# A change to a kernel

A Trainium2 kernel in raw Bass. Each change is traced through the code before it is run; then its result is given, and at the end why.

## The inputs

From the reference program:

~~~python
D_MODEL = 1024
BATCH = 1
SEQ = 512
DEPTH = 2
N_EVEN = (DEPTH + 1) // 2
N_ODD = DEPTH // 2
NORM_EPS = 1e-6
SSD_HEAD_DIM = 64
SSD_HEADS = 16
SSD_GROUPS = 2
SSD_HEADS_PER_GROUP = SSD_HEADS // SSD_GROUPS
SSD_STATE = 128
SSD_CHUNK = 128
CONV_WIDTH = 4
D_SSM = SSD_HEADS * SSD_HEAD_DIM
CONV_DIM = D_SSM + 2 * SSD_GROUPS * SSD_STATE
GLA_HEADS = 4
GLA_KEY_DIM = D_MODEL // 2
GLA_VAL_DIM = D_MODEL
GLA_HEAD_K = GLA_KEY_DIM // GLA_HEADS
GLA_HEAD_V = GLA_VAL_DIM // GLA_HEADS
GLA_GATE_RANK = 16
GLA_GATE_NORM = 16.0
GLA_CHUNK = 64
IN_SIZES = (D_SSM, CONV_DIM, SSD_HEADS, GLA_KEY_DIM, GLA_KEY_DIM, GLA_VAL_DIM, GLA_VAL_DIM, GLA_GATE_RANK)
IN_COLS = sum(IN_SIZES)
MIX_WIDTH = D_SSM + GLA_VAL_DIM
MLA_HEADS = 16
MLA_NOPE = 64
MLA_ROPE = 32
MLA_V = 64
MLA_Q_RANK = 384
MLA_KV_RANK = 256
ROPE_THETA = 10000.0
ATTN_BLOCK = 128
FFN_HIDDEN = -(-(8 * D_MODEL) // (3 * 256)) * 256
DEPTH_2 = 1
HG_HEADS = 8
HG_DK = 128
HG_DV = 128
HG_CHUNK = 64
RET_HEADS = 4
def setup_inputs(seed=0):
    out = dict(first_inputs(seed))
    for name, value in second_inputs(seed + 1).items():
        if name != "x":
            out[name + "_2"] = value
    return out
def setup_inputs(seed=0):
    import zlib
    import numpy as np
    out = dict(_drawn_inputs(seed))
    spreads = {}
    factors = {'ssd_norm': 2.933,
     'gla_norm': 3.985,
     'mix_norm_odd': 5.926,
     'q_lora_norm': 8.0,
     'kv_lora_norm': 6.973,
     'q_nope_norm': 8.0,
     'q_rope_norm': 8.0,
     'k_nope_norm': 8.0,
     'k_rope_norm': 8.0,
     'norm_mix_w_2': 3.226,
     'hg_norm_w_2': 24.043,
     'norm_ffn_w_2': 27.424,
     'final_norm_w_2': 7.752}
    for name, (base, spread) in spreads.items():
        noise = np.random.default_rng([zlib.crc32(name.encode()), seed]).standard_normal(out[name].shape)
        drawn = base * np.exp(spread * noise) if base else spread * noise
        out[name] = jnp.asarray(drawn.astype(out[name].dtype))
    for name, factor in factors.items():
        out[name] = (out[name] * factor).astype(out[name].dtype)
    return out
~~~

## The kernel

This version passes the check below. Parts that the changes do not touch are left out, as marked.

~~~python
import math
from contextlib import ExitStack, nullcontext
import numpy as np
import concourse.bass as bass
from concourse import mybir
F32 = mybir.dt.float32
F32R = mybir.dt.float32r
I32 = mybir.dt.int32
U32 = mybir.dt.uint32
ALU = mybir.AluOpType
ACT = mybir.ActivationFunctionType
AX = mybir.AxisListType
P = 128
# ... lines 14 to 34 left out
        self.tally, self.engine, self.n = tally, engine, 0
# ... lines 36 to 41 left out
def const_table():
# ... lines 43 to 45 left out
    out = {"ident": eye, "ones": np.ones((P, P), f), "tri": (s[:, None] <= s[None, :]).astype(f)}
# ... lines 47 to 101 left out
class Core:
    def __init__(self, nc, ctx, dram):
# ... lines 104 to 112 left out
        self.basic = self.sb(ctx, "basic", [P, 3 * P])
# ... lines 114 to 116 left out
        self.ident = self.basic[:, 0:P]
        self.ones = self.basic[:, P:2 * P]
        self.tri = self.basic[:, 2 * P:3 * P]
        self.ps = ctx.enter_context(nc.psum_tensor("ps", [P, 8, T], F32))
# ... lines 121 to 183 left out
def start(c, block, x_dram, then, weight, sq):
    at = CONST_AT["ident"][0]
# ... lines 186 to 189 left out
    def _(sp):
# ... lines 191 to 193 left out
        for k in range(1, DT):
# ... lines 195 to 197 left out
            if k == 1:
                sp.dma_start(c.basic[:], c.dram["consts"][:, at:at + 3 * P]).then_inc(basic_loaded.sem, 16)
# ... lines 200 to 240 left out
def occupy(c, pe, bank, n):
    for _ in range(n):
        pe.matmul(c.ps[:, bank, 0:3 * P], c.ident, c.basic[:, 0:3 * P], start=True, stop=True)
# ... lines 244 to 254 left out
class Input:
# ... lines 256 to 297 left out
    def turn(self, pe):
        c = self.c
        pe.wait_ge(c.rstd_done.sem, c.rstd_done.at(1))
        for j in range(NCH):
            mm = pe.transpose(c.ps[:, RS, j * P:(j + 1) * P], c.r[:, j * P:(j + 1) * P], c.ident)
# ... lines 303 to 852 left out
CARRY = NCH - 1
OFF = [0, 512, 896, 1152]
WID = 1280
class StateSpace:
# ... lines 857 to 967 left out
    def tensor(self, pe, i):
        c = self.c
        if i == 1:
            pe.wait_ge(self.acum_made.sem, self.acum_made.at(1))
            for x, rows in enumerate((self.dt, self.acum)):
                for j in range(NCH):
                    at = x * P + j * 32
                    mm = pe.transpose(c.ps[:, 2, at:at + NH], rows[:, j * P:(j + 1) * P], c.ident[0:NH, 0:NH])
            mm.then_inc(self.acum_turned.sem, 1)
def ssd(c, z, xbc, state, then):
# ... lines 978 to 981 left out
    with ExitStack() as ctx:
# ... lines 983 to 985 left out
        Bt = c.sb(ctx, "b_rows", [P, NG, CARRY, P])
        S = c.sb(ctx, "state", [P, NG, CARRY, T])
# ... lines 988 to 995 left out
        with nc.Block() as block:
# ... lines 997 to 1003 left out
            def _(pe):
# ... lines 1005 to 1013 left out
                for g in range(NG):
                    for j in range(CARRY):
                        mm = pe.transpose(c.ps[:, 2 + g, j * P:(j + 1) * P], Bf(g, j), c.ident)
                    mm.then_inc(b_turned.sem, 1)
                for n in range(8):
# ... lines 1019 to 1021 left out
                    for q in range(4):
                        mm = pe.transpose(c.ps[:, 4 + n % 2, q * P:(q + 1) * P], xs(4 * f + q)[:, j * P:(j + 1) * P], c.ident)
                    mm.then_inc(x_turned.sem, 1)
                for n in range(2 * CARRY):
                    g, j = n // CARRY, n % CARRY
# ... lines 1027 to 1033 left out
                for k in range(DT):
# ... lines 1035 to 1053 left out
                    if k % 4 == 0:
                        pe.wait_ge(s_made.sem, s_made.at(CARRY * (g + 1)))
# ... lines 1056 to 1064 left out
            def _(act):
                for g in range(NG):
                    act.wait_ge(b_turned.sem, b_turned.at(g + 1))
                    act.copy(Bt[:, g, :, :], c.ps[:, 2 + g, 0:CARRY * P].rearrange("p (j n) -> p j n", j=CARRY)
# ... lines 1069 to 1090 left out
            def _(pool):
                pool.sem_inc(c.lo_done.sem, 2)
                for n in range(2 * CARRY):
                    g, j = n // CARRY, n % CARRY
# ... lines 1095 to 1107 left out
            def _(dve):
# ... lines 1109 to 1125 left out
                def states(n):
                    g, j = n // CARRY, n % CARRY
# ... lines 1128 to 1153 left out
                    keep_x(n)
                    weights(0, n)
                for n in range(4, 8):
                    keep_x(n)
                    if n > 4:
                        states(n - 5)
                for j in range(4):
                    weights(1, j)
                    if j < 3:
                        states(CARRY + j)
                pair(0)
                for k in range(1, DT):
                    pair(k)
                    join(k - 1)
                join(DT - 1)
                dve.wait_ge(added.sem, added.at(DT))
    c.started = (2, 1)
    c.spend(NG, cb_made, cb_kept, b_turned, b_kept, y_summed, y_log, y_rstd)
    c.spend(DT, y_squared)
    c.spend(2 * CARRY, left_made, s_summed, s_made)
    c.spend(2 * CARRY - NG, s_decayed)
    c.spend(DT, x_turned, x_kept, weights_made, inside, outside, carried_in, skipped, added, gated, z_made)
    state.close()
def silu_steps(c, x, n):
    return [lambda act, k=k: act.activation(x[:, k, :], x[:, k, :], ACT.Silu).then_inc(c.g_ready.sem, 1)
            for k in range(n)] + [lambda act: act.wait_ge(c.g_ready.sem, c.g_ready.at(n))]
def log_and_exp(act):
    act.preload_act_table_set(LOG_AND_EXP)
def scaled(c, x, n, factor):
    def program(dve):
        dve.tensor_scalar(x[:, 0:n, :], x[:, 0:n, :], factor, None, ALU.mult).then_inc(c.h_ready.sem, 1)
        dve.wait_ge(c.h_ready.sem, c.h_ready.at(1))
    return program
def forget_attention(c, q, k, F, v, out, gate, masks, masks_loaded, then):
    nc = c.nc
    H, LV, MASKED = 8, 7, 5
    BASE = (2, 6, 4)
    with ExitStack() as ctx:
        A = c.sb(ctx, "scores", [P, 4, T])
        G = c.sb(ctx, "gate_products", [P, 2, T])
        dec = c.sb(ctx, "chunk_decay", [P, H, NCH])
        kendT = c.sb(ctx, "kendT", [P, 2, CARRY * P])
        S = c.sb(ctx, "S", [P, 2, CARRY, P])
        sq = c.sb(ctx, "sq", [P, 2, T])
        tally = c.tally
        zeroed, diag_done, q_made, level_done, region_done = (
            tally("zeroed"), tally("diag_done"), tally("q_made"), tally("level_done"), tally("region_done"))
        moved, grown, kept, base_kept = tally("moved"), tally("grown"), tally("kept"), tally("base_kept")
        turned, turn_kept, s_summed, s_made = tally("turned"), tally("turn_kept"), tally("s_summed"), tally("s_made")
        summed, o_squared, o_free, o_summed, o_log, o_rstd, gated = (
            tally("summed"), tally("o_squared"), tally("o_free"), tally("o_summed"), tally("o_log"), tally("o_rstd"),
            tally("gated"))
        def level(h, l):
            return 2 * MASKED * (h // 2) + 2 * l + h % 2 + 1
        def region(h, l):
            return 4 * (h // 2) + 2 * (l - MASKED) + h % 2 + 1
        def move(h, l):
            return 2 * (2 * LV * (h // 2) + 2 * (l - 1) + h % 2 + 1)
        def growth(h, l):
            return 2 * LV * (h // 2) + 2 * (l - 1) + h % 2 + 1
        def products(h, w):
            if w == 1:
                return F(h)
            if w == P:
                return dec[:, h, :]
            at = T - 2 * T // w
            return G[:, h % 2, at:at + T // w]
        def cut(t, j):
            return t[:, j * P:(j + 1) * P]
        with nc.Block() as block:
            @block.sync
            def _(sp):
                for s, piece in enumerate(then):
                    sp.dma_start(c.ring[:, s * SLOT:s * SLOT + D], piece
                                 ).then_inc((c.slot0_loaded, c.slot1_loaded)[s].sem, 16)
            @block.tensor
            def _(pe):
                def diagonal(h):
                    if h >= 3:
                        pe.wait_ge(base_kept.sem, base_kept.at(h - 2))
# ... lines 1234 to 1241 stand in the diff
                        pe.wait_ge(moved.sem, moved.at(move(h, l)))
                    if l < MASKED:
                        n = level(h, l) - 1
                        if n >= 2:
                            pe.wait_ge(kept.sem, kept.at(n - 1))
                        for j in range(NCH):
                            mm = pe.matmul(cut(c.ps[:, n % 2, :], j), cut(k(h), j), cut(q(h), j), start=True, stop=True)
                        mm.then_inc(level_done.sem, 1)
                        return
                    for b in range(T // (2 * w)):
                        left, right = slice(2 * w * b, 2 * w * b + w), slice(2 * w * b + w, 2 * w * (b + 1))
                        rows = slice(2 * w * b % P, 2 * w * b % P + w)
                        mm = pe.matmul(c.ps[rows, BASE[h % 3], right], k(h)[:, left], q(h)[:, right], start=True, stop=True)
                    mm.then_inc(region_done.sem, 1)
                def turn(h):
                    pe.wait_ge(moved.sem, moved.at(move(h, LV)))
                    if h:
                        pe.wait_ge(turn_kept.sem, turn_kept.at(h))
                    for j in range(CARRY):
                        mm = pe.transpose(cut(c.ps[:, 3, :], j), cut(k(h), j), c.ident)
                    mm.then_inc(turned.sem, 1)
                def states(h):
                    pe.wait_ge(turn_kept.sem, turn_kept.at(h + 1))
                    if h >= 2:
                        pe.wait_ge(o_log.sem, o_log.at(h // 2 * 2))
                    if h % 2:
                        pe.wait_ge(s_made.sem, s_made.at(CARRY * h))
                    for j in range(CARRY):
                        mm = pe.matmul(cut(c.ps[:, 7, :], j), cut(kendT[:, h % 2, :], j), cut(v(j), h), start=True, stop=True)
                    mm.then_inc(s_summed.sem, 1)
                def outputs(h):
                    pe.wait_ge(base_kept.sem, base_kept.at(h + 1))
                    pe.wait_ge(s_made.sem, s_made.at(CARRY * (h + 1)))
                    if h:
                        pe.wait_ge(o_free.sem, o_free.at(h))
                    for j in range(NCH):
                        o = cut(c.ps[:, 5, :], j)
                        mm = pe.matmul(o, cut(v(j), h), cut(A[:, h % 4, :], j), start=True, stop=j == 0)
                        if j:
                            mm = pe.matmul(o, S[:, h % 2, j - 1, :], cut(q(h), j), start=False, stop=True)
                    mm.then_inc(summed.sem, 1)
                def sum_squares(h):
                    if h:
                        pe.wait_ge(o_log.sem, o_log.at(h))
                    pe.wait_ge(o_squared.sem, o_squared.at(h + 1))
                    pe.matmul(c.ps[:, 7, :], c.ones, sq[:, h % 2, :], start=True, stop=True).then_inc(o_summed.sem, 1)
                diagonal(0)
                diagonal(1)
                for a in range(0, H, 2):
                    for l in range(LV):
                        scores(a, l)
                        scores(a + 1, l)
                        if l == LV - 1 and a + 2 < H:
                            diagonal(a + 2)
                            diagonal(a + 3)
                        if a and l == 0:
                            turn(a - 2)
                            turn(a - 1)
                        if a and l in (1, 2):
                            states(a + l - 3)
                        if a and l in (3, 4):
                            outputs(a + l - 5)
                        if a and l in (5, 6):
                            sum_squares(a + l - 7)
                turn(H - 2)
                turn(H - 1)
                states(H - 2)
                states(H - 1)
                outputs(H - 2)
                outputs(H - 1)
                sum_squares(H - 2)
                sum_squares(H - 1)
            @block.scalar
            def _(act):
                def keep_turn(h):
                    act.wait_ge(turned.sem, turned.at(h + 1))
                    if h >= 2:
                        act.wait_ge(s_summed.sem, s_summed.at(h - 1))
                    act.copy(kendT[:, h % 2, :], c.ps[:, 3, 0:CARRY * P]).then_inc(turn_kept.sem, 1)
                def outputs(h):
# ... lines 1322 to 1342 left out
            def _(dve):
# ... lines 1344 to 1377 left out
                def masked(h, l, bank):
                    return dve.copy_predicated(A[:, h % 4, :].rearrange("p (n t) -> p n t", t=P),
                                               cut(masks, l).unsqueeze(1).broadcast_to([P, NCH, P]),
                                               c.ps[:, bank, :].rearrange("p (n t) -> p n t", t=P))
                def states(h):
# ... lines 1383 to 1385 left out
                    for j in range(CARRY):
                        n = CARRY * h + j
                        bank = cut(c.ps[:, 7, :], j)
# ... lines 1389 to 1408 left out
                dve.wait_ge(s_made.sem, s_made.at(CARRY * H))
# ... lines 1410 to 1427 left out
    c.spend(CARRY * H, s_made)
# ... lines 1429 to 1512 left out
def direct_attention(c, x, v, out, gate, then):
    nc = c.nc
    H, W = 4, 2 * P
    with ExitStack() as ctx:
        kendT = c.sb(ctx, "kendT", [P, 2, T])
        S = c.sb(ctx, "S", [P, 2, 3, W])
# ... lines 1519 to 1524 left out
        with nc.Block() as block:
# ... lines 1526 to 1531 left out
            def _(pe):
                def cut(t, j):
                    return t[:, j * P:(j + 1) * P]
# ... lines 1535 to 1545 left out
                def turn(h):
                    if h:
                        pe.wait_ge(turn_kept.sem, turn_kept.at(h))
                    for j in range(CARRY):
                        mm = pe.transpose(cut(c.ps[:, 2, :], j), cut(x.kend(h), j), c.ident)
                    mm.then_inc(turned.sem, 1)
                def states(h):
                    pe.wait_ge(turn_kept.sem, turn_kept.at(h + 1))
                    for j in range(CARRY):
                        n = CARRY * h + j
                        if n >= 2:
                            pe.wait_ge(s_made.sem, s_made.at(n - 1))
                        pe.matmul(c.ps[:, 3 + n % 2, 0:W], cut(kendT[:, h % 2, :], j), v(j)[:, h * W:(h + 1) * W],
                                  start=True, stop=True).then_inc(s_summed.sem, 1)
                def outputs(h):
                    pe.wait_ge(kept.sem, kept.at(2 * h + 2))
                    pe.wait_ge(s_made.sem, s_made.at(CARRY * (h + 1)))
                    if h:
                        pe.wait_ge(o_free.sem, o_free.at(2 * h))
                    for y in range(2):
                        for j in range(NCH):
                            o = cut(c.ps[:, 5 + y, :], j)
                            mm = pe.matmul(o, v(j)[:, h * W + y * P:h * W + (y + 1) * P], cut(x.A[:, h % 2, :], j),
                                           start=True, stop=j == 0)
                            if j:
                                mm = pe.matmul(o, S[:, h % 2, j - 1, y * P:(y + 1) * P], cut(x.qbegin(h), j),
# ... lines 1572 to 1593 left out
            def _(act):
                def keep_turn(h):
                    act.wait_ge(turned.sem, turned.at(h + 1))
                    if h >= 2:
                        act.wait_ge(s_summed.sem, s_summed.at(CARRY * (h - 1)))
                    act.copy(kendT[:, h % 2, 0:CARRY * P], c.ps[:, 2, 0:CARRY * P]).then_inc(turn_kept.sem, 1)
# ... lines 1600 to 1628 left out
            def _(dve):
# ... lines 1630 to 1640 left out
                def states(h):
                    for j in range(CARRY):
                        n = CARRY * h + j
# ... lines 1644 to 1658 left out
                dve.wait_ge(s_made.sem, s_made.at(CARRY * H))
# ... lines 1660 to 1672 left out
    c.spend(CARRY * H, s_summed, s_made)
# ... lines 1674 to 1956 left out
def latent_attention(c, then, q, oq, x_in, run):
# ... lines 1958 to 1965 left out
    with ExitStack() as ctx:
# ... lines 1967 to 2002 left out
        with nullcontext(run) as block:
# ... lines 2004 to 2047 left out
            def _(pe):
# ... lines 2049 to 2129 left out
                def turn(n):
# ... lines 2131 to 2138 left out
                    for j in range(i + 1):
                        mm = pe.transpose(c.ps[:, 3 + n % 2, j * P:(j + 1) * P], probs[n % 3][:, j * P:(j + 1) * P], c.ident)
# ... lines 2141 to 2150 left out
                def turn_out(k):
# ... lines 2152 to 2154 left out
                    for i in range(NCH):
                        mm = pe.transpose(c.ps[:, 7, i * P:(i + 1) * P], heads_out[k % 2][:, i, :], c.ident)
# ... lines 2157 to 2847 left out
def peer_stream(c, hh, hl, out):
    nc, d = c.nc, c.dram
    w = d["w_peer_q"]
    with ExitStack() as ctx:
# ... lines 2852 to 2929 left out
        with nc.Block() as block:
# ... lines 2931 to 3185 left out
            def _(pe):
# ... lines 3187 to 3210 left out
                def turn_x(g):
# ... lines 3212 to 3214 left out
                    for k in range(4):
                        mm = pe.transpose(c.ps[:, 4 + g % 2, k * P:(k + 1) * P], c.xT[:, half * 4 + k, t * P:(t + 1) * P],
                                          c.ident)
# ... lines 3218 to 3259 left out
                for x in range(3):
                    for t in range(1, NCH):
                        mm = pe.transpose(c.ps[:, 2 + x, (t - 1) * P:t * P], chosen[:, t, x, :], c.ident)
# ... lines 3263 to 3306 left out
            def _(dve):
                ch = Chain(c.dve_chain, dve)
                dve.sem_inc(weight_lo_done.sem, 4)
                dve.tensor_copy(identR[:], c.ident).then_inc(ident_made.sem, 1)
# ... lines 3311 to 3573 left out
~~~

## The check

Each version is built for the chip and then run in the instruction-level simulator with its race detector on. The run must end, and the outputs must be finite and agree with the reference within bounds. A version can fail by a data race, a semaphore race, a deadlock, NaN or inf, wrong values, a read of memory that it has not written, or a refusal by the build. The simulator fills memory that was never written with NaN and refuses most reads of bytes that still belong to an earlier tile. The race detector takes semaphore waits and drains, with what follows from them, as order. Queue order serves between TensorE's matmuls and transposes, except in the row-tile case below; on another engine it does not order a compute instruction's write after an earlier compute instruction's read, whatever the distance. It also counts as data races, when nothing orders them, two engines on one PSUM bank and 32-partition quadrant, reads included; two matmuls from different row tiles of one tiling mode into one bank and quadrant; and two Pool instructions in which different Q7 cores both read or both write the same 16 partitions, the cores being counted from each operand's start partition. A wait on an engine's compute instruction covers its earlier compute instructions. Most reads of SBUF or PSUM bytes last written under another tensor's name are refused, padding included.

## Change 1, to the kernel above

~~~diff
--- before.py
+++ after.py
@@ -1234,8 +1234,13 @@
                     for j in range(NCH):
                         mm = pe.matmul(cut(c.ps[:, BASE[h % 3], :], j), cut(k(h), j), cut(q(h), j), start=True, stop=True)
                     mm.then_inc(diag_done.sem, 1)
+                def idle():
+                    for _ in range(2):
+                        pe.matmul(cut(c.ps[:, 3, :], CARRY), c.ident, c.basic[:, 0:P], start=True, stop=True)
                 def scores(h, l):
                     w = 2 ** l
+                    if l:
+                        idle()
                     if l == 0:
                         pe.wait_ge(q_made.sem, q_made.at(h + 1))
                     else:
~~~

### Trace

1. The single hunk adds `idle()`: two matmuls with output `cut(c.ps[:, 3, :], CARRY)`, so PSUM bank 3, columns 384:512, all 128 partitions. The operands are `c.ident` and `c.basic[:, 0:P]`. `scores(h, l)` calls it for every l from 1 to 6, as its first work after `w = 2 ** l`. No wait, increment, tile or tag is added.

2. Are the operands legal and written? `c.basic` is [P, 3 * P], loaded by `sp.dma_start(c.basic[:], ...)` in `start`, and `c.ident` is its first 128 columns. Each matmul is 128x128 by 128x128, 128 fp32 output columns, inside one bank. `occupy` uses the same pair of tensors, and `turn` in this same block already reads `c.ident`. TensorE only reads both, so nothing here is refused or unwritten, and the output values are identity values that are finite.

3. Does the extra write damage data? Bank 3 in this block belongs to `turn(h)`: for j = 0, 1, 2 it transposes into columns 0:128, 128:256, 256:384. The reader is `act.copy(kendT[:, h % 2, :], c.ps[:, 3, 0:CARRY * P])`, columns 0:384. `idle` writes 384:512, so the bytes are disjoint. `start=True` clears the written-bits of the whole bank, but each transpose into it stands alone and no sum stays open. Values therefore survive.

4. Do the other banks meet it? Levels use `n % 2`, banks 0 and 1; bases use 2, 6, 4; outputs use 5; states and squares use 7. Only bank 3 is concerned. TensorE against TensorE there has queue order, and both are full-height tiles, so row tiles do not come in.

5. First trips, a = 0. l = 0 calls no `idle`. l = 1..6 call it twice per level, once for h = 0 and once for h = 1. No `turn` has yet been issued, so `keep_turn(0)` sits behind `act.wait_ge(turned.sem, turned.at(1))` and no printed read of bank 3 can run. The first pair of heads is clean as printed.

6. Next, a = 2. At l = 0 TensorE issues scores(2, 0), scores(3, 0), then `turn(0)` and `turn(1)`. `turn(1)` waits `turn_kept.at(1)`, so the copy of head 0 is finished before its transposes. It then ends with `mm.then_inc(turned.sem, 1)`, bringing `turned` to 2. The very next work is scores(2, 1), whose first act is `idle()`.

7. Is the copy of head 1 ordered with that `idle`? `keep_turn(1)` waits `turned.at(2)`, an increment on the last transpose before the idle matmuls. It has no printed wait on them. On the TensorE side, the first wait that covers this copy is `turn_kept.at(h + 1)` with h = 1, value 2, in `states(1)`. That call follows scores(2, 2) and scores(3, 2). `states(0)`, after l = 1, waits only for 1. So the idles of l = 1 and l = 2, eight matmuls into bank 3, precede the first wait that covers the ScalarE read.

8. Does disjointness by column excuse it? The Trainium skill's PSUM page says that two engines on the same bank and 32-partition quadrant at once collide even when they touch different columns, and asks for guarding by bank and quadrant. Both accesses span all four quadrants. The check counts this as a data race.

9. Could another path order them? `idle` stands before the `moved` wait in `scores`, so even that wait does not come in front of the first one at l = 1. The copy cannot precede `turned` = 2, and between that increment and the first `idle` there is no TensorE wait at all. The reverse order, idles before the copy, would need ScalarE to wait on a later TensorE signal before `keep_turn(1)`; the calls that place it are left out. The printed `keep_turn` holds only `turned`, and for h >= 2 `s_summed.at(h - 1)`.

10. Middle and last trips. a = 4 has `turn(3)` followed at once by `idle()` in scores(4, 1), with `turn_kept.at(4)` first met in `states(3)`; a = 6 repeats this with `turn(5)`. For h = 3, `s_summed.at(2)` was met back in a = 2, by `states(1)`, so it adds no later order. After a = 6 the closing `turn(6)` and `turn(7)` have no `idle` behind them. Three exposed windows remain: the copies of heads 1, 3 and 5.

11. Hang check: no increment is moved, and `idle` waits for nothing, so the wait graph is unchanged. Values stay right by step 3. The forecast is a bank conflict between TensorE's idle write and ScalarE's copy out of bank 3, first met at a = 2, l = 1. The remaining doubt is the unprinted ScalarE order named in step 9.

Verdict before the run: it fails with a data race (chance of passing: 4 in 100).

### Result

The version failed with a data race.

~~~text
PsumBankConflict: PSUM bank conflict (core 0): Activation READ(ps) and the earlier PE WRITE(ps) both use PSUM bank 3, partitions 0-31, and nothing orders them: the earlier instruction is PE instruction #6874 and engine Activation is only synchronized with PE instructions through #6866.
Prior Instruction I-10264 :  PE Matmult out=[dt.float32@ps_set+1920:[[4096, 128], [1, 128]]] in=[dt.float32@basic_8_set:[[384, 128], [1, 128]], dt.float32@basic_8_set:[[384, 128], [1, 128]]] start_tensor_calc=True stop_tensor_calc=True tile_size=(128, 128) tile_position=(0, 0) 
Current Instruction I-10780 : ACT TensorCopy wait:S[turned_138]>=2 out=[dt.float32@kendT_81_set+384:[[768, 128], [1, 384]]] in=[dt.float32@ps_set+1536:[[4096, 128], [1, 384]]]  update:S[turn_kept_139]++1
~~~

## Trying a fix

Step 7 found this: `turned_138>=2` marks ScalarE's copy for head 1, and PE #6874, an `idle` write at +1920 in bank 3, lies beyond #6866, the last PE instruction ordered before it. The idles of levels 1 and 2 need a bank already guarded there; their own level bank is.

~~~diff
--- before.py
+++ after.py
@@ -1235,11 +1235,14 @@
                         mm = pe.matmul(cut(c.ps[:, BASE[h % 3], :], j), cut(k(h), j), cut(q(h), j), start=True, stop=True)
                     mm.then_inc(diag_done.sem, 1)
-                def idle():
+                def idle(bank):
                     for _ in range(2):
-                        pe.matmul(cut(c.ps[:, 3, :], CARRY), c.ident, c.basic[:, 0:P], start=True, stop=True)
+                        pe.matmul(cut(c.ps[:, bank, :], CARRY), c.ident, c.basic[:, 0:P], start=True, stop=True)
                 def scores(h, l):
                     w = 2 ** l
+                    n = level(h, l) - 1
+                    if l < MASKED and n >= 2:
+                        pe.wait_ge(kept.sem, kept.at(n - 1))
                     if l:
-                        idle()
+                        idle(n % 2 if l < MASKED else 3)
                     if l == 0:
                         pe.wait_ge(q_made.sem, q_made.at(h + 1))
@@ -1247,7 +1250,4 @@
                         pe.wait_ge(moved.sem, moved.at(move(h, l)))
                     if l < MASKED:
-                        n = level(h, l) - 1
-                        if n >= 2:
-                            pe.wait_ge(kept.sem, kept.at(n - 1))
                         for j in range(NCH):
                             mm = pe.matmul(cut(c.ps[:, n % 2, :], j), cut(k(h), j), cut(q(h), j), start=True, stop=True)
~~~

For l below 5, `idle` now writes the bank that its level overwrites next, after the same `kept` wait. That wait only moves ahead of another TensorE wait with no increment between, so no new deadlock arises. At l = 5 and 6 bank 3 is safe: `states(a - 1)` has waited for both copies, and the next copy needs a later `turned`. The doubt is an unprinted access to bank 3 by another engine. Chance of passing: 93 in 100.

The patched version passed the check.

The run passed, so the conflict is gone and the earlier `kept` wait brought no deadlock; a chip did not run it. It cures the fault by moving the idles of levels 1 and 2 out of bank 3, into their level's own bank behind its `kept` wait. The lines that increment `kept` are left out, so the pass, not the printed code, shows that this wait covers the last read of that bank. Levels 3 and 4 changed bank without need, and the idles of levels 1 to 4 can no longer fill the `kept` wait. "`states(a - 1)` has waited for both copies" fails at `a = 0`, where no `turn` has been issued.

## Why change 1 failed

The check and the Trainium skill's PSUM page give the rule: two engines on one bank and quadrant need an order, disjoint columns included. Before the change only `turn` wrote bank 3 in the printed lines of this block, from head 1 on behind `turn_kept`; the first `idle` after `turn(1)` has no wait for that head's copy in front of it. A chip would be harmed whenever the two accesses overlap: the page reports status 1004 and wrong data in colliding reads.

The trace in hindsight. The forecast was right. Steps 6 and 8 hold, and step 7 holds for the reported idle; its count of eight idles holds too. For heads 3 and 5, step 10 holds on the TensorE side, where no wait stands before the first `idle`, but the ScalarE order rests on left-out lines. Step 7's claim that `states(1)` holds the first covering wait rested on left-out lines, since the producers of `moved` and `kept` are not printed. The message confirms one conflict, with the copy of head 1; the `l = 2` idles and the windows of heads 3 and 5 were not reported separately. Step 9's doubt about an unseen ScalarE order is settled for that copy. The pass of the patched version agrees with the cause, but does not test each window alone.

To carry over. When filler matmuls are added to a PSUM bank that another engine reads or writes, check by bank and quadrant, even for unused columns, that TensorE has already waited for that access to complete, or that the access waits for an increment on the last filler or on a later TensorE matmul, transpose or drain, directly or through other waits.
